# A change to a kernel

A Trainium2 kernel in raw Bass. Each change is traced through the code before it is run; then its result is given, and at the end why.

## The inputs

From the reference program:

~~~python
D_MODEL = 1024
BATCH = 1
SEQ = 512
DEPTH = 2
HEAD_DIM = 64
N_HEADS_A = 8
N_HEADS_B = 8
WIDTH_A = N_HEADS_A * HEAD_DIM
WIDTH_B = N_HEADS_B * HEAD_DIM
DILATED_CONFIGS = ((128, 1), (512, 4), (2048, 16))
SEG = 128
Q_BLOCK = 128
RET_HEADS = 4
RET_QK_DIM = D_MODEL // RET_HEADS
RET_V_DIM = 2 * D_MODEL // RET_HEADS
RET_CHUNK = 128
MLP_HIDDEN = 4 * D_MODEL
RMS_EPS = 1e-6
GN_EPS = 1e-6
EVEN_IN = 3 * WIDTH_A + 3 * WIDTH_B + N_HEADS_B
ODD_IN = 6 * D_MODEL
N_EVEN = (DEPTH + 1) // 2
N_ODD = DEPTH // 2
kernel_name = "hybrid_dilated_fox_retention_trunk"
_drawn_inputs = setup_inputs
def setup_inputs(seed: int = 0) -> dict:
    key = jax.random.key(seed)
    ks = jax.random.split(key, 12)
    f32 = jnp.float32
    out_scale = (2.0 * DEPTH) ** -0.5
    def dense(k, shape, fan_in, scale=1.0):
        return jax.random.normal(k, shape, f32) * (scale * fan_in ** -0.5)
    return {
        "x": jax.random.normal(ks[0], (BATCH, SEQ, D_MODEL), f32),
        "norm_mix_g": 1.0 + 0.02 * jax.random.normal(ks[1], (DEPTH, D_MODEL), f32),
        "norm_ffn_g": 1.0 + 0.02 * jax.random.normal(ks[2], (DEPTH, D_MODEL), f32),
        "even_w_in": dense(ks[3], (N_EVEN, D_MODEL, EVEN_IN), D_MODEL),
        "even_b_f": 2.0 + 0.5 * jax.random.normal(ks[4], (N_EVEN, N_HEADS_B), f32),
        "even_w_out": dense(ks[5], (N_EVEN, WIDTH_A + WIDTH_B, D_MODEL), WIDTH_A + WIDTH_B, out_scale),
        "odd_w_in": dense(ks[6], (N_ODD, D_MODEL, ODD_IN), D_MODEL),
        "odd_w_out": dense(ks[7], (N_ODD, 2 * D_MODEL, D_MODEL), 2 * D_MODEL, out_scale),
        "ffn_w_in": dense(ks[8], (DEPTH, D_MODEL, MLP_HIDDEN), D_MODEL),
        "ffn_w_out": dense(ks[9], (DEPTH, MLP_HIDDEN, D_MODEL), MLP_HIDDEN, out_scale),
        "final_g": 1.0 + 0.02 * jax.random.normal(ks[10], (D_MODEL,), f32),
    }
def setup_inputs(seed=0):
    import zlib
    import numpy as np
    out = dict(_drawn_inputs(seed))
    spreads = {}
    factors = {'norm_mix_g': 3.677, 'norm_ffn_g': 3.289, 'final_g': 2.927}
    for name, (base, spread) in spreads.items():
        noise = np.random.default_rng([zlib.crc32(name.encode()), seed]).standard_normal(out[name].shape)
        drawn = base * np.exp(spread * noise) if base else spread * noise
        out[name] = jnp.asarray(drawn.astype(out[name].dtype))
    for name, factor in factors.items():
        out[name] = (out[name] * factor).astype(out[name].dtype)
    return out
~~~

## The kernel

This version passes the check below. Parts that the changes do not touch are left out, as marked.

~~~python
from contextlib import ExitStack
import numpy as np
import concourse.bass as bass
from concourse import mybir
F32 = mybir.dt.float32
F32R = mybir.dt.float32r
BF16 = mybir.dt.bfloat16
ALU = mybir.AluOpType
ACT = mybir.ActivationFunctionType
P = 128
S = 512
D = 1024
TT = S // P
KT = D // P
HD = 64
WA = 512
NPAIR = 8
NHEAD = 16
NFOX = 8
RH = 4
RV = 512
HID = 4096
CHUNKS = HID // D
EPS = 1e-6
PASSES = ((0, 0), (0, 1), (1, 0))
NEG = -1e30
BIG = 3.0e38
PAN_E, PAN_M0, PAN_O, PAN_M1, PANELS = 0, 8, 24, 40, 56
JOB_E, JOB_M0, JOB_O, JOB_M1 = 0, 33, 97, 177
AEV_M0, AEV_O, AEV_M1 = 24, 56, 104
DEV_M0, DEV_O, DEV_M1 = 9, 41, 73
DEV_END = 105
E_PANELS = [("v", 0), ("qk", 0), ("qk", 1), ("qk", 2), ("v", 1), ("qk", 3), ("out", 0), ("out", 1)]
GATE_JOB = 4
def e_first_job(n):
    return 4 * n + (1 if n >= 1 else 0)
def e_job_of(pair, which):
    panel = {0: 1, 1: 2, 2: 3, 3: 5}[pair // 2]
    return e_first_job(panel) + 2 * (pair % 2) + which
def e_aev(job):
    return job + 1 if job < GATE_JOB else job
STEP_AFTER = {7: [0], 8: [1], 9: [2], 10: [3], 11: [4], 12: [5], 13: [6], 14: [7], 15: [None],
              19: [8], 21: [9], 22: [10], 23: [11], 24: [12, 13, 14, 15, None]}
UNITS = ((3,), (2, 0), (1,))
ORDER = (3, 2, 0, 1)
OFF = {3: 0, 2: 512, 0: 896, 1: 1024}
# ... lines 47 to 58 left out
TURN_AFTER_JOB = {16: 3, 24: 7}
def trunk(nc, x_in, norm_mix_g, norm_ffn_g, even_w_in, even_b_f, even_w_out, odd_w_in, odd_w_out,
# ... lines 61 to 69 left out
    with ExitStack() as ctx:
        def sb(name, shape, dt=F32):
            return ctx.enter_context(nc.sbuf_tensor(name, shape, dt))
        def sem(name):
            return ctx.enter_context(nc.semaphore(name))
        slots = [[sb(f"w_{part}{s}", [P, 8, 512], F32R) for part in ("hi", "lo")] for s in range(2)]
        raw = sb("raw", [P, 4, 2, 512])
        x = sb("x", [P, TT, D])
        hT = [sb(f"hT_{part}", [P, KT, S], F32R) for part in ("hi", "lo")]
# ... lines 79 to 81 left out
        ident = sb("ident", [P, P])
# ... lines 83 to 86 left out
        bias_f = sb("bias_f", [NFOX, 1])
# ... lines 88 to 103 left out
        delta = arena[:, 8960:9472]
        lncount = arena[:, 9472:9984]
# ... lines 106 to 108 left out
        causal = table[:, 0, 0:P]
        xn = arena[:, 4096:6144].rearrange("p (s n) -> p s n", s=2)
        junk = arena[:, 6656:7680]
        relu_sb = arena[:, 0:1024].rearrange("p (s n) -> p s n", s=2)
# ... lines 113 to 118 left out
        ATT_OFF = (0, 512, 896, 1152)
# ... lines 120 to 122 left out
        bank = [ctx.enter_context(nc.psum_tensor(f"bank{i}", [P, 512], F32)) for i in range(8)]
        raw_landed = [sem(f"raw_landed{c}") for c in range(4)]
        hi_split = sem("hi_split")
        lo_split = sem("lo_split")
        job_done = sem("job_done")
        aev = sem("aev")
        dev = sem("dev")
        x_landed = [sem(f"x_landed{t}") for t in range(TT)]
        const_landed = sem("const_landed")
        wf_landed = sem("wf_landed")
        gain_landed = sem("gain_landed")
        decay_landed = sem("decay_landed")
        consts_made = sem("consts_made")
# ... lines 136 to 141 left out
        xn_ready = sem("xn_ready")
        xnT_done = sem("xnT_done")
        hT_hi = sem("hT_hi")
        hT_lo = sem("hT_lo")
# ... lines 146 to 183 left out
        block = ctx.enter_context(nc.Block())
        @block.sync
        def _(sp):
            for t in range(TT):
                sp.dma_start(x[:, t, :], x_tiles[t]).then_inc(x_landed[t], 16)
            def quarter(n, c, srcs):
                if not (isinstance(n, int) and n == 0):
                    sp.wait_ge(lo_split, 4 * n + c - 3)
                for e, src in enumerate(srcs):
                    dst = raw[:, c, e, :]
                    if len(src.shape) == 3:
                        dst = dst.rearrange("p (w n) -> p w n", w=2)
                    sp.dma_start(dst, src).then_inc(raw_landed[c], 16)
            def plain(w, r0, c0):
                return [w[bass.ds(r0 + P * k, P), bass.ds(c0, 512)] for k in range(KT)]
            def query_key(w, c0, width):
                return [w[P * k:P * k + P, bass.ds(c0, 2 * width)].rearrange("p (w n) -> p w n", w=2)[:, :, 0:256]
                        for k in range(KT)]
            def panel(n, srcs):
                for c in range(4):
                    quarter(n, c, srcs[2 * c:2 * c + 2])
            def e_panel(n):
                kind, i = E_PANELS[n]
                if kind == "v":
                    return plain(w_even, 0, 3 * WA * i + 2 * WA)
                if kind == "qk":
                    return query_key(w_even, 3 * WA * (i // 2) + 256 * (i % 2), WA)
                return plain(w_eout, 0, 512 * i)
            panel(0, e_panel(0))
            for ap, src in ((ident, c_ident), (causal, c_causal), (delta, c_delta), (lncount, c_lncount),
                            (bias_f[:, :], even_b_f.rearrange("a f -> f a"))):
                with nc.allow_non_contiguous_dma(reason="eight biases, one a partition"):
                    sp.dma_start(ap if ap is not ident else ident[:, :], src).then_inc(const_landed, 16)
            sp.dma_start(wf[:, :, :], w_even[:, 6 * WA:6 * WA + NFOX].rearrange("(k p) n -> p k n", p=P)
                         ).then_inc(wf_landed, 16)
            for n in range(1, PAN_M0):
                panel(n, e_panel(n))
            def mlp(layer, base, c):
                w1, w2 = ffn_w_in[layer], ffn_w_out[layer]
                for e in range(2):
                    panel(base + 4 * c + e, plain(w1, 0, 1024 * c + 512 * e))
                for e in range(2):
                    panel(base + 4 * c + 2 + e, plain(w2, 1024 * c, 512 * e))
            with sp.Fori(0, CHUNKS) as c:
                mlp(0, PAN_M0, c)
            def head_qk(h):
                v = w_odd[:, 0:2 * D].rearrange("r (w n) -> r w n", w=2)
                return [v[P * k:P * k + P, :, bass.ds(256 * h, 256)] for k in range(KT)]
            def head_out(h):
                return [w_oout[bass.ds(512 * h + P * c, P), 512 * f:512 * f + 512] for c in range(4) for f in range(2)]
# ... lines 234 to 250 left out
        def _(pe):
            def job(parity, stat, mov, slot_waits, kts=KT, first=None):
                for k in range(kts):
                    slot_waits(k)
                    for n, (a, b) in enumerate(PASSES):
                        mm = pe.matmul(bank[parity][:, :] if first is None else bank[parity][0:first, :],
                                       stat(k, a), mov(k, b),
                                       start=(k == 0 and n == 0), stop=(k == kts - 1 and n == 2))
                mm.then_inc(job_done, 1)
            def nowait(k):
                pass
            def quarter_wait(n):
                def w(k):
                    if k % 2 == 0:
                        pe.wait_ge(lo_split, 4 * n + k // 2 + 1)
                return w
            def turn_xn(norm):
                for t in range(TT):
                    pe.wait_ge(xn_ready, 4 * norm + t + 1)
                    for b in range(2):
                        if t == 3:
                            pe.wait_ge(hT_lo, 8 * norm + b + 1)
                        dst = bank[2 + 2 * (t % 3) + b]
                        for k in range(4):
                            mm = pe.transpose(dst[:, P * k:P * k + P], xn[:, t % 2, P * (4 * b + k):P * (4 * b + k) + P],
                                              ident[:, :])
                        mm.then_inc(xnT_done, 1)
                pe.wait_ge(hT_lo, 8 * (norm + 1))
            pe.wait_ge(const_landed, 16 * 5)
            turn_xn(0)
            def scores_unit(h, u):
                q = 3 * h + u
                ready = ((4 * h - 1), 4 * h, 4 * h + 1)[u]
                if ready > 0:
                    pe.wait_ge(logit_ready, ready)
                if u == 0:
                    pair = h // 2
                    pe.wait_ge(aev, e_aev(e_job_of(pair, 1)))
                dst = bank[2 + q % 2]
                col = 0
                rows = slice(HD * (h % 2), HD * (h % 2) + HD)
                st = (h // 2) % 2
                fox = h >= 8
                for tb in UNITS[u]:
                    n = P * (tb + 1)
                    mm = pe.matmul(dst[:, col:col + n], qk_sb[rows, st, 0, P * tb:P * tb + P],
                                   qk_sb[rows, st, 1, 0:n], start=True, stop=not fox)
                    if fox:
                        mm = pe.matmul(dst[:, col + n - P:col + n], ident_bf[:, :], causal_bf[:, :],
                                       start=False, stop=True)
                    col += n
                mm.then_inc(score_done, 1)
            def turn_prob(h, u):
                q = 3 * h + u
# ... lines 305 to 332 left out
            def turn_output(pair):
                pe.wait_ge(o_norm, pair + 1)
                if pair:
                    pe.wait_ge(oT_lo, pair)
                for t in range(TT):
                    mm = pe.transpose(bank[7][:, P * t:P * t + P], o_sb[:, P * t:P * t + P], ident[:, :])
                mm.then_inc(oT_done, 1)
            def attention(j):
                for h, g, pair in attention_steps(j):
                    if pair is not None:
                        turn_output(pair)
                    for u in range(3):
                        if h is not None:
                            scores_unit(h, u)
                        if g is not None:
                            turn_prob(g, u)
                    if g is not None:
                        gather_values(g)
                if j in TURN_AFTER_JOB:
                    turn_output(TURN_AFTER_JOB[j])
            def e_job_free(j):
                if j < 2:
                    return
                p = j - 2
                if p == GATE_JOB:
                    pe.wait_ge(dev, 1)
                elif p < 25:
                    pe.wait_ge(aev, e_aev(p))
                else:
                    pe.wait_ge(dev, 1 + p - 24)
            pe.wait_ge(consts_made, 2)
            for n, (kind, i) in enumerate(E_PANELS):
                w = slots[n % 2]
                for q in range(4):
                    j = e_first_job(n) + q
                    e_job_free(j)
                    waits = quarter_wait(n) if q == 0 else nowait
                    if kind == "v":
                        job(j % 2, lambda k, a: hT[a][:, k, P * q:P * q + P], lambda k, b: w[b][:, k, :], waits)
                    elif kind == "qk":
                        c = 256 * (q % 2) + P * (q // 2)
                        job(j % 2, lambda k, a: w[a][:, k, c:c + P], lambda k, b: hT[b][:, k, :], waits)
                    else:
                        def both(k, waits=waits, j=j):
                            waits(k)
                            if j == e_first_job(6):
                                pe.wait_ge(oT_lo, k + 1)
                        job(j % 2, lambda k, a: oT[a][:, k, P * q:P * q + P], lambda k, b: w[b][:, k, :], both)
                    attention(j)
                if n == 0:
                    e_job_free(GATE_JOB)
                    pe.wait_ge(wf_lo, 1)
                    job(GATE_JOB % 2, lambda k, a: wf_split[a][:, k, :], lambda k, b: hT[b][:, k, :], nowait,
                        first=NFOX)
            def mlp(c, pan, jobs, avs, dvs):
                for j in range(8):
                    w = slots[j // 4]
                    if j < 2:
                        pe.wait_ge(dev, dvs + 8 * c - 1 + j)
                    else:
                        pe.wait_ge(aev, avs + 8 * c + j - 1)
                    waits = quarter_wait(pan + 4 * c + j // 4) if j % 4 == 0 else nowait
                    col = P * (j % 4)
                    job((jobs + j) % 2, lambda k, a: w[a][:, k, col:col + P], lambda k, b: hT[b][:, k, :], waits)
                for q in range(8):
                    w = slots[q // 4]
                    if q < 2:
                        pe.wait_ge(aev, avs + 8 * c + 7 + q)
                    else:
                        pe.wait_ge(dev, dvs + 8 * c + q - 1)
                    waits = quarter_wait(pan + 4 * c + 2 + q // 4) if q % 4 == 0 else nowait
                    def both(k, waits=waits, q=q):
                        waits(k)
                        if q == 0:
                            pe.wait_ge(hid_lo, (avs_hid[jobs]) + 8 * c + k + 1)
                    t = q % 4
                    job((jobs + q) % 2, lambda k, a: hid[a][:, k, P * t:P * t + P], lambda k, b: w[b][:, k, :], both)
            avs_hid = {JOB_M0: 0, JOB_M1: 32}
            turn_xn(1)
            with pe.Fori(0, CHUNKS) as c:
                mlp(c, PAN_M0, JOB_M0, AEV_M0, DEV_M0)
            turn_xn(2)
            def r_free(h, stage, q):
                if stage == "qk":
                    if q < 2:
                        pe.wait_ge(aev, AEV_O + 12 * h - 1 + q)
                    else:
                        pe.wait_ge(aev, AEV_O + 12 * h + q - 1)
                elif stage == "out":
                    if q < 2:
                        pe.wait_ge(aev, AEV_O + 12 * h + q + (-1 if isinstance(h, int) else 3))
                    else:
                        pe.wait_ge(dev, DEV_O + 8 * (h - 1) + q - 1)
                elif stage == "v":
                    if q < 2 and not (isinstance(h, int) and h == 0):
                        pe.wait_ge(dev, DEV_O + 8 * (h - 1) + 7 + q)
                    else:
                        pe.wait_ge(aev, AEV_O + 12 * h + 3 + q)
                else:
                    pe.wait_ge(aev, AEV_O + 12 * h + 7 + q)
            def r_qk(h, n, s):
                w = slots[s]
                for q in range(4):
                    r_free(h, "qk", q)
                    job((JOB_O + q) % 2, lambda k, a: w[a][:, k, P * q:P * q + P], lambda k, b: hT[b][:, k, :],
                        quarter_wait(n) if q == 0 else nowait)
            def r_vg(h, n, s, stage):
                w = slots[s]
                for q in range(4):
                    r_free(h, stage, q)
                    job((JOB_O + q) % 2, lambda k, a: hT[a][:, k, P * q:P * q + P], lambda k, b: w[b][:, k, :],
                        quarter_wait(n) if q == 0 else nowait)
            def r_scores(h):
                for s in range(4):
                    if s == 0:
                        pe.wait_ge(aev, AEV_O + 12 * h + 4)
                    if s >= 2:
                        pe.wait_ge(att_ready, 4 * h + s - 1)
                    n = S - P * s
                    for w in range(2):
                        mm = pe.matmul(bank[2 + s % 2][:, 0:n], rk_sb[:, w, P * s:P * s + P],
                                       rq_sb[:, w, P * s:S], start=(w == 0), stop=(w == 1))
                    mm.then_inc(rs_done, 1)
            def r_values(h):
                pe.wait_ge(aev, AEV_O + 12 * h + 8)
                for t in range(4):
                    pe.wait_ge(att_ready, 4 * h + t + 1)
                    for s in range(t + 1):
                        o = ATT_OFF[s] + P * (t - s)
                        mm = pe.matmul(bank[4 + t][:, :], att[:, o:o + P], v_sb[:, s, :],
                                       start=(s == 0), stop=(s == t))
                    mm.then_inc(ro_done, 1)
            def r_turn(h):
                for k in range(4):
                    if k >= 2:
                        pe.wait_ge(yT_lo, 4 * h + k - 1)
                    for t in range(4):
                        if k == 0:
                            pe.wait_ge(y_ready, 4 * h + t + 1)
                        mm = pe.transpose(bank[2 + k % 2][:, P * t:P * t + P], y_sb[:, t, P * k:P * k + P], ident[:, :])
                    mm.then_inc(yT_done, 1)
            def r_out(h, n, s, at):
                w = [slots[s][b][:, :, :].rearrange("p (k f) n -> p k (f n)", f=2) for b in range(2)]
                for q in range(8):
                    r_free(at, "out", q)
                    f, t = q // 4, q % 4
                    def waits(k, q=q):
                        if q == 0:
                            pe.wait_ge(lo_split, 4 * n + k + 1)
                            pe.wait_ge(yT_lo, 4 * h + k + 1)
                    job((JOB_O + q) % 2, lambda k, a: yT[a][:, k, P * t:P * t + P],
                        lambda k, b: w[b][:, k, 512 * f:512 * f + 512], waits, kts=4)
            r_qk(0, PAN_O, 0)
            r_vg(0, PAN_O + 1, 1, "v")
            r_scores(0)
            r_vg(0, PAN_O + 2, 0, "g")
# ... lines 489 to 496 left out
                r_values(h)
            r_turn(RH - 1)
            r_out(RH - 1, PAN_O + 15, 1, RH)
            turn_xn(3)
            with pe.Fori(0, CHUNKS) as c:
                mlp(c, PAN_M1, JOB_M1, AEV_M1, DEV_M1)
        @block.scalar
        def _(act):
            def split(n, c, slot, first_job=None):
                if first_job is not None:
                    act.wait_ge(job_done, first_job)
                act.wait_ge(raw_landed[c], 32 * n + 32)
                nc.scalar.activation(slots[slot][0][:, 2 * c:2 * c + 2, :], raw[:, c], ACT.Copy).then_inc(hi_split, 1)
            def square_sum(norm, t):
                if norm == 0:
                    act.wait_ge(x_landed[t], 16)
                else:
                    act.wait_ge(dev, (DEV_M0, DEV_O, DEV_M1, DEV_END)[norm - 1] - 3 + t)
                if norm >= 1 or t >= 1:
                    act.wait_ge(ss_ready, 4 * norm + t)
                nc.scalar.activation(junk, x[:, t, :], ACT.Square, accum_out=ssum[:, t:t + 1]).then_inc(ss_ready, 1)
            def hT_parts(norm, t):
                for b in range(2):
                    act.wait_ge(xnT_done, 8 * norm + 2 * t + b + 1)
                    nc.scalar.activation(hT[0][:, 4 * b:4 * b + 4, P * t:P * t + P],
                                         bank[2 + 2 * (t % 3) + b][:, :].rearrange("p (k n) -> p k n", k=4),
                                         ACT.Copy).then_inc(hT_hi, 1)
            def norm_tiles(norm):
                for t in range(TT):
                    square_sum(norm, t)
                    if t >= 1 and norm < 4:
                        hT_parts(norm, t - 1)
                if norm < 4:
                    hT_parts(norm, TT - 1)
            for t in range(TT):
                square_sum(0, t)
                if t >= 1:
                    hT_parts(0, t - 1)
                split(0, t, 0)
            hT_parts(0, TT - 1)
            act.wait_ge(wf_landed, 16)
            nc.scalar.activation(wf_split[0][:, :, :], wf[:, :, :], ACT.Copy).then_inc(wf_hi, 1)
            def exps(h, tbs):
                for tb in tbs:
                    c = ORDER.index(tb)
                    act.wait_ge(logit_ready, 4 * h + c + 1)
                    n = P * (tb + 1)
                    v = prob[:, h % 2, OFF[tb]:OFF[tb] + n]
                    pair, k = h // 2, 2 * tb + h % 2
                    nc.scalar.activation(v, v, ACT.Exp, bias=negmax[:, h % 2, c:c + 1], scale=-1.0,
                                         accum_out=den[:, pair % 2, k:k + 1]).then_inc(prob_ready, 1)
            def attention(j):
                for h, g, pair in attention_steps(j):
                    if pair is not None:
                        output_hi(pair)
                    if h is not None:
                        exps(h, (3, 2, 0))
                    if g is not None:
                        act.wait_ge(ptT_done, 3 * g + 3)
                        nc.scalar.activation(probT[:, OFF[1]:OFF[1] + 256], bank[4 + (3 * g + 2) % 2][:, 0:256],
                                             ACT.Copy).then_inc(pt_c, 1)
                    if h is not None:
                        exps(h, (1,))
                if j in TURN_AFTER_JOB:
                    output_hi(TURN_AFTER_JOB[j])
            def output_hi(pair):
                act.wait_ge(oT_done, pair + 1)
                nc.scalar.activation(oT[0][:, pair, :], bank[7][:, :], ACT.Copy).then_inc(oT_hi, 1)
            for n, (kind, i) in enumerate(E_PANELS):
                for q in range(4):
# ... lines 567 to 576 left out
                    if kind == "qk":
                        pair, which = 2 * i + q // 2, q % 2
                        act.wait_ge(job_done, j + 1)
                        if pair >= 2:
                            act.wait_ge(score_done, 6 * (pair - 1))
                        nc.scalar.activation(qk_sb[:, pair % 2, which, :], bank[j % 2][:, :], ACT.Copy,
                                             scale=HD ** -0.5 if which == 0 else 1.0).then_inc(aev, 1)
                    if not late:
                        attention(j)
                if n == 0:
                    act.wait_ge(gate_abs, 1)
                    nc.scalar.activation(gate[:, 2, :], gate[:, 1, :], ACT.Exp, scale=-1.0).then_inc(gate_exp, 1)
                    act.wait_ge(gate_exp, 1)
                    nc.scalar.activation(gate[:, 1, :], gate[:, 2, :], ACT.Ln, bias=1.0).then_inc(gate_ln, 1)
            def mlp(c, pan, jobs, hids, last=False):
                for j in range(8):
                    n = 4 * c + j // 4
                    split(pan + n + 1, j % 4, (j // 4 + 1) % 2, jobs + 16 * c + j if j % 4 == 0 else None)
                    act.wait_ge(job_done, jobs + 16 * c + j + 1)
                    nc.scalar.activation(relu_sb[:, j % 2, :], bank[(jobs + j) % 2][:, :], ACT.Relu).then_inc(aev, 1)
                    act.wait_ge(sq_ready, hids + 8 * c + j + 1)
                    nc.scalar.activation(hid[0][:, j, :], sq_sb[:, j % 2, :], ACT.Copy).then_inc(hid_hi, 1)
                for q in range(8):
                    if not (last and q >= 4):
                        n = 4 * c + 2 + q // 4
                        split(pan + n + 1, q % 4, (q // 4 + 1) % 2, jobs + 16 * c + 8 + q if q % 4 == 0 else None)
            norm_tiles(1)
            with act.Fori(0, CHUNKS) as c:
                mlp(c, PAN_M0, JOB_M0, 0)
            norm_tiles(2)
            def r_evac(h, n, s, stage, jobs):
                for q in range(4):
                    split(n + 1, q, 1 - s, jobs if q == 0 else None)
                    act.wait_ge(job_done, jobs + q + 1)
                    src = bank[(JOB_O + q) % 2][:, :]
                    if stage == "qk":
                        dst = (rq_sb if q < 2 else rk_sb)[:, q % 2, :]
                    else:
                        dst = (v_sb if stage == "v" else y_sb)[:, q, :]
                    nc.scalar.activation(dst, src, ACT.Silu if stage == "g" else ACT.Copy).then_inc(aev, 1)
            def r_scale(h):
                for t in range(4):
                    act.wait_ge(gn_r, 4 * h + t + 1)
                    act.wait_ge(y_part, 4 * h + t + 1)
                    nc.scalar.activation(y_sb[:, t, :], y_sb[:, t, :], ACT.Copy,
                                         scale=gn_rstd[:, t:t + 1]).then_inc(y_ready, 1)
            def r_turn(h):
                for k in range(4):
                    act.wait_ge(yT_done, 4 * h + k + 1)
                    nc.scalar.activation(yT[0][:, k, :], bank[2 + k % 2][:, :], ACT.Copy).then_inc(yT_hi, 1)
            def r_out_split(n, s, jobs):
                for c in range(4):
                    split(n + 1, c, 1 - s, jobs if c == 0 else None)
# ... lines 630 to 641 left out
            r_turn(RH - 1)
            r_out_split(PAN_O + 15, 1, JOB_O + 72)
            norm_tiles(3)
            with act.Fori(0, CHUNKS - 1) as c:
                mlp(c, PAN_M1, JOB_M1, 32)
            mlp(CHUNKS - 1, PAN_M1, JOB_M1, 32, last=True)
            norm_tiles(4)
        @block.vector
        def _(dve):
            def split(n, c, slot):
                dve.wait_ge(hi_split, 4 * n + c + 1)
                nc.vector.tensor_tensor(slots[slot][1][:, 2 * c:2 * c + 2, :], raw[:, c],
                                        slots[slot][0][:, 2 * c:2 * c + 2, :].bitcast(F32),
                                        ALU.subtract).then_inc(lo_split, 1)
            def variance(norm, t):
                dve.wait_ge(ss_ready, 4 * norm + t + 1)
                nc.vector.tensor_scalar(var[:, t:t + 1], ssum[:, t:t + 1], 1.0 / D, EPS, ALU.mult,
                                        ALU.add).then_inc(var_ready, 1)
            def normed(norm, t):
                if t == 0:
                    dve.wait_ge(gain_landed, 16 * (norm + 1))
                dve.wait_ge(rstd_ready, 4 * norm + t + 1)
                if norm < 4 and t >= 2:
                    dve.wait_ge(xnT_done, 8 * norm + 2 * (t - 2) + 2)
                if norm == 4 and t >= 2:
                    dve.wait_ge(out_saved[t % 2], 16)
                nc.vector.scalar_tensor_tensor(out=xn[:, t % 2, :], in0=x[:, t, :], scalar=rstd[:, t:t + 1],
                                               in1=gain[:, :], op0=ALU.mult, op1=ALU.mult).then_inc(xn_ready, 1)
            def hT_parts(norm, t):
                for b in range(2):
                    dve.wait_ge(hT_hi, 8 * norm + 2 * t + b + 1)
                    hi = hT[0][:, 4 * b:4 * b + 4, P * t:P * t + P].bitcast(F32)
                    nc.vector.tensor_tensor(hT[1][:, 4 * b:4 * b + 4, P * t:P * t + P],
                                            bank[2 + 2 * (t % 3) + b][:, :].rearrange("p (k n) -> p k n", k=4),
                                            hi, ALU.subtract).then_inc(hT_lo, 1)
            def residual(parity, f, t, jobs_done):
                dve.wait_ge(job_done, jobs_done)
                v = x[:, t, 512 * f:512 * f + 512]
                nc.vector.tensor_tensor(v, bank[parity][:, :], v, ALU.add).then_inc(dev, 1)
            def norm_tiles(norm, last_residual=None):
                for t in range(TT):
                    if last_residual is not None:
                        last_residual(t)
                    variance(norm, t)
                    normed(norm, t)
                    if t >= 1 and norm < 4:
                        hT_parts(norm, t - 1)
                if norm < 4:
                    hT_parts(norm, TT - 1)
            for t in range(TT):
                variance(0, t)
                normed(0, t)
                if t >= 1:
                    hT_parts(0, t - 1)
                split(0, t, 0)
            hT_parts(0, TT - 1)
            dve.wait_ge(const_landed, 16 * 5)
            nc.vector.tensor_copy(ident_bf[:, :], ident[:, :]).then_inc(consts_made, 1)
            nc.vector.tensor_copy(causal_bf[:, :], causal).then_inc(consts_made, 1)
            dve.wait_ge(wf_hi, 1)
            nc.vector.tensor_tensor(wf_split[1][:, :, :], wf[:, :, :], wf_split[0][:, :, :].bitcast(F32),
# ... lines 703 to 724 left out
            def copy_probT(g, u):
                dve.wait_ge(ptT_done, 3 * g + u + 1)
                o = OFF[UNITS[u][0]]
                nc.vector.tensor_copy(probT[:, o:o + 512], bank[4 + (3 * g + u) % 2][:, :]).then_inc(pt_ab, 1)
# ... lines 729 to 742 left out
            def output_lo(pair):
                dve.wait_ge(oT_hi, pair + 1)
                nc.vector.tensor_tensor(oT[1][:, pair, :], bank[7][:, :], oT[0][:, pair, :].bitcast(F32),
                                        ALU.subtract).then_inc(oT_lo, 1)
            def attention(j):
                for h, g, pair in attention_steps(j):
                    if pair is not None:
                        output_lo(pair)
                    for u in range(3):
                        if h is not None:
                            logits(h, u)
                        if g is not None and u < 2:
                            copy_probT(g, u)
                    if g is not None and g % 2 == 1:
                        normalise(g // 2)
                if j in TURN_AFTER_JOB:
                    output_lo(TURN_AFTER_JOB[j])
# ... lines 760 to 787 left out
            def mlp(c, pan, jobs, avs, hids, norm=None):
                for j in range(8):
                    split(pan + 4 * c + j // 4 + 1, j % 4, (j // 4 + 1) % 2)
                    dve.wait_ge(hid_lo, hids + 8 * c + j - 1) if (hids or j >= 2 or not isinstance(c, int)) else None
                    dve.wait_ge(aev, avs + 8 * c + j + 1)
                    nc.vector.tensor_tensor(sq_sb[:, j % 2, :], relu_sb[:, j % 2, :], relu_sb[:, j % 2, :],
                                            ALU.mult).then_inc(sq_ready, 1)
                    dve.wait_ge(hid_hi, hids + 8 * c + j + 1)
                    nc.vector.tensor_tensor(hid[1][:, j, :], sq_sb[:, j % 2, :], hid[0][:, j, :].bitcast(F32),
                                            ALU.subtract).then_inc(hid_lo, 1)
                for q in range(8):
                    if not (norm == 4 and q >= 4):
                        split(pan + 4 * c + 3 + q // 4, q % 4, (q // 4 + 1) % 2)
                    residual((jobs + q) % 2, q // 4, q % 4, jobs + 16 * c + 8 + q + 1)
                    if norm is not None and q >= 4:
                        t = q % 4
                        variance(norm, t)
                        normed(norm, t)
                        if t >= 1 and norm < 4:
                            hT_parts(norm, t - 1)
                if norm is not None and norm < 4:
                    hT_parts(norm, TT - 1)
# ... lines 810 to 813 left out
            def r_split(n, s):
                for c in range(4):
                    split(n + 1, c, 1 - s)
            def r_decay(h, table_row):
                for s in range(4):
                    n = S - P * s
                    dve.wait_ge(rs_done, 4 * h + s + 1)
                    nc.vector.tensor_tensor(att[:, ATT_OFF[s]:ATT_OFF[s] + n], bank[2 + s % 2][:, 0:n],
                                            table_row(n), ALU.mult).then_inc(att_ready, 1)
            def r_norm(h):
                def stats(t):
                    nc.vector.bn_stats(gn_stats[:, t, :], bank[4 + t][:, :]).then_inc(gn_st, 1)
                def aggregate(t):
                    nc.vector.bn_aggr(gn_mv[:, t, :], gn_stats[:, t, :]).then_inc(gn_ag, 1)
# ... lines 828 to 848 left out
            def r_turn(h):
                for k in range(4):
                    dve.wait_ge(yT_hi, 4 * h + k + 1)
                    nc.vector.tensor_tensor(yT[1][:, k, :], bank[2 + k % 2][:, :], yT[0][:, k, :].bitcast(F32),
                                            ALU.subtract).then_inc(yT_lo, 1)
            def r_out(n, s, jobs, norm=None):
                for q in range(8):
                    if q % 2 == 0:
                        split(n + 1, q // 2, 1 - s)
                    residual((JOB_O + q) % 2, q // 4, q % 4, jobs + q + 1)
                    if norm is not None and q >= 4:
                        t = q % 4
                        variance(norm, t)
                        normed(norm, t)
                        if t >= 1:
                            hT_parts(norm, t - 1)
                if norm is not None:
                    hT_parts(norm, TT - 1)
# ... lines 867 to 887 left out
        def _(pool):
            nc.gpsimd.memset(half_neg[:, :], -0.5).then_inc(half_made, 1)
            def load_gain(norm):
                if norm:
                    pool.wait_ge(xn_ready, 4 * norm)
                pool.dma_start(gain[:, :], gains[norm].to_broadcast([P, D])).then_inc(gain_landed, 16)
            def inv_std(norm):
                for t in range(TT):
                    pool.wait_ge(var_ready, 4 * norm + t + 1)
                    nc.gpsimd.tensor_tensor(rstd[:, t:t + 1], var[:, t:t + 1], half_neg[:, :],
                                            ALU.pow).then_inc(rstd_ready, 1)
            load_gain(0)
            pool.wait_ge(half_made, 1)
            inv_std(0)
            load_gain(1)
            for h in range(8):
                if h == 0:
                    pool.wait_ge(consts_made, 2)
                if h >= 2:
                    pool.wait_ge(logit_ready, 4 * (h - 1))
                nc.gpsimd.tensor_scalar(table[:, h % 2, :], delta, -(2.0 ** -(h + 1)), None,
                                        ALU.mult).then_inc(table_tmp, 1)
                pool.wait_ge(table_tmp, h + 1)
                nc.gpsimd.tensor_tensor(table[:, h % 2, :], table[:, h % 2, :], lncount, ALU.add).then_inc(table_ready, 1)
                if h == 1:
                    pool.wait_ge(negc_ready, 1)
                    pool.dma_start(negc_dram, negc).then_inc(negc_saved, 16)
            pool.wait_ge(negc_saved, 16)
            for h in range(8, 16):
                pool.wait_ge(logit_ready, 4 * (h - 1))
                pool.dma_start(table[:, h % 2, :], negc_dram[h - 8:h - 7, :].to_broadcast([P, S])
                               ).then_inc(bias_landed[h % 2], 16)
            inv_std(1)
            load_gain(2)
            pool.dma_start(decay, c_decay).then_inc(decay_landed, 16)
            inv_std(2)
            load_gain(3)
            def gn_inv_std(h):
                for t in range(4):
                    pool.wait_ge(gn_v, 4 * h + t + 1)
                    nc.gpsimd.tensor_tensor(gn_rstd[:, t:t + 1], gn_var[:, t:t + 1], half_neg[:, :],
                                            ALU.pow).then_inc(gn_r, 1)
            with pool.Fori(0, RH) as h:
                gn_inv_std(h)
            inv_std(3)
            load_gain(4)
            inv_std(4)
_INS = ["x", "norm_mix_g", "norm_ffn_g", "even_w_in", "even_b_f", "even_w_out", "odd_w_in", "odd_w_out",
# ... lines 936 to 940 left out
    causal = np.where(np.arange(P)[None, :] > p, NEG, 0.0).astype(np.float32)
    dist = p + (S - P) - j
    count = (dist >= 0) * ((dist <= 128) * 1 + (dist % 4 == 0) + (dist % 16 == 0))
    lncount = np.where(count > 0, np.log(np.maximum(count, 1)), NEG).astype(np.float32)
# ... lines 945 to 950 left out
def kernel(**inputs):
# ... lines 952 to 955 left out
    for name, a in [(n, inputs[n]) for n in _INS] + list(constants().items()):
        a = np.ascontiguousarray(a)
        arrays[f"in_{name}"] = a
        args.append(nc.dram_tensor(f"in_{name}", a.shape, mybir.dt.from_np(a.dtype), kind="ExternalInput").ap())
    args.append(nc.dram_tensor("out_0", (1, S, D), F32, kind="ExternalOutput").ap())
    negc_dram = nc.dram_tensor("negc_dram", (NFOX, S), F32, kind="Internal").ap()
# ... lines 962 to 965 left out
~~~

## The check

Each version is built for the chip and then run in the instruction-level simulator with its race detector on. The run must end, and the outputs must be finite and agree with the reference within bounds. A version can fail by a data race, a semaphore race, a deadlock, NaN or inf, wrong values, a read of memory that it has not written, or a refusal by the build. The simulator fills memory that was never written with NaN and refuses most reads of bytes that still belong to an earlier tile. The race detector takes semaphore waits and drains, with what follows from them, as order. Queue order serves between TensorE's matmuls and transposes, except in the row-tile case below; on another engine it does not order a compute instruction's write after an earlier compute instruction's read, whatever the distance. It also counts as data races, when nothing orders them, two engines on one PSUM bank and 32-partition quadrant, reads included; two matmuls from different row tiles of one tiling mode into one bank and quadrant; and two Pool instructions in which different Q7 cores both read or both write the same 16 partitions, the cores being counted from each operand's start partition. A wait on an engine's compute instruction covers its earlier compute instructions. Most reads of SBUF or PSUM bytes last written under another tensor's name are refused, padding included.

## Change 1, to the kernel above

~~~diff
--- before.py
+++ after.py
@@ -264,20 +264,35 @@
                     if k % 2 == 0:
                         pe.wait_ge(lo_split, 4 * n + k // 2 + 1)
                 return w
-            def turn_xn(norm):
-                for t in range(TT):
-                    pe.wait_ge(xn_ready, 4 * norm + t + 1)
-                    for b in range(2):
-                        if t == 3:
-                            pe.wait_ge(hT_lo, 8 * norm + b + 1)
-                        dst = bank[2 + 2 * (t % 3) + b]
-                        for k in range(4):
-                            mm = pe.transpose(dst[:, P * k:P * k + P], xn[:, t % 2, P * (4 * b + k):P * (4 * b + k) + P],
-                                              ident[:, :])
-                        mm.then_inc(xnT_done, 1)
-                pe.wait_ge(hT_lo, 8 * (norm + 1))
+            def turn_xn(norm, t):
+                pe.wait_ge(xn_ready, 4 * norm + t + 1)
+                for b in range(2):
+                    if t >= 2:
+                        pe.wait_ge(hT_lo, 8 * norm + 2 * (t - 2) + b + 1)
+                    dst = bank[4 + 2 * (t % 2) + b]
+                    for k in range(4):
+                        mm = pe.transpose(dst[:, P * k:P * k + P],
+                                          xn[:, t % 2, P * (4 * b + k):P * (4 * b + k) + P], ident[:, :])
+                    mm.then_inc(xnT_done, 1)
+            def first_panel(norm, n, slot):
+                w = slots[slot]
+                turn_xn(norm, 2)
+                for half in range(2):
+                    pe.wait_ge(hT_lo, 8 * norm + 4 * half + 4)
+                    for q in range(4):
+                        if half == 0 and q == 2:
+                            turn_xn(norm, 3)
+                        c = 256 * half
+                        for k in range(KT):
+                            if half == 0 and q == 0 and k % 2 == 0:
+                                pe.wait_ge(lo_split, 4 * n + k // 2 + 1)
+                            for i, (a, b) in enumerate(PASSES):
+                                mm = pe.matmul(bank[q][:, c:c + 256], w[a][:, k, P * q:P * q + P],
+                                               hT[b][:, k, c:c + 256],
+                                               start=(k == 0 and i == 0), stop=(k == KT - 1 and i == 2))
+                        if half == 1:
+                            mm.then_inc(job_done, 1)
             pe.wait_ge(const_landed, 16 * 5)
-            turn_xn(0)
             def scores_unit(h, u):
                 q = 3 * h + u
                 ready = ((4 * h - 1), 4 * h, 4 * h + 1)[u]
@@ -291,6 +306,8 @@
                 rows = slice(HD * (h % 2), HD * (h % 2) + HD)
                 st = (h // 2) % 2
                 fox = h >= 8
+                if h == 8 and u == 0:
+                    pe.wait_ge(consts_made, 2)
                 for tb in UNITS[u]:
                     n = P * (tb + 1)
                     mm = pe.matmul(dst[:, col:col + n], qk_sb[rows, st, 0, P * tb:P * tb + P],
@@ -360,13 +377,16 @@
                     pe.wait_ge(aev, e_aev(p))
                 else:
                     pe.wait_ge(dev, 1 + p - 24)
-            pe.wait_ge(consts_made, 2)
             for n, (kind, i) in enumerate(E_PANELS):
                 w = slots[n % 2]
                 for q in range(4):
                     j = e_first_job(n) + q
                     e_job_free(j)
                     waits = quarter_wait(n) if q == 0 else nowait
+                    if n == 0:
+                        for t in ((0, 1), (2,), (3,), ())[q]:
+                            turn_xn(0, t)
+                        pe.wait_ge(hT_lo, 2 * (q + 1))
                     if kind == "v":
                         job(j % 2, lambda k, a: hT[a][:, k, P * q:P * q + P], lambda k, b: w[b][:, k, :], waits)
                     elif kind == "qk":
@@ -378,14 +398,18 @@
                             if j == e_first_job(6):
                                 pe.wait_ge(oT_lo, k + 1)
                         job(j % 2, lambda k, a: oT[a][:, k, P * q:P * q + P], lambda k, b: w[b][:, k, :], both)
+                        if i == 1 and q in (1, 2):
+                            turn_xn(1, q - 1)
                     attention(j)
                 if n == 0:
                     e_job_free(GATE_JOB)
                     pe.wait_ge(wf_lo, 1)
                     job(GATE_JOB % 2, lambda k, a: wf_split[a][:, k, :], lambda k, b: hT[b][:, k, :], nowait,
                         first=NFOX)
-            def mlp(c, pan, jobs, avs, dvs):
-                for j in range(8):
+            def mlp(c, pan, jobs, avs, dvs, first=None, last=None):
+                if first is not None:
+                    first_panel(first, pan, 0)
+                for j in range(0 if first is None else 4, 8):
                     w = slots[j // 4]
                     if j < 2:
                         pe.wait_ge(dev, dvs + 8 * c - 1 + j)
@@ -407,11 +431,13 @@
                             pe.wait_ge(hid_lo, (avs_hid[jobs]) + 8 * c + k + 1)
                     t = q % 4
                     job((jobs + q) % 2, lambda k, a: hid[a][:, k, P * t:P * t + P], lambda k, b: w[b][:, k, :], both)
+                    if last is not None and q in (5, 6):
+                        turn_xn(last, q - 5)
             avs_hid = {JOB_M0: 0, JOB_M1: 32}
-            turn_xn(1)
-            with pe.Fori(0, CHUNKS) as c:
+            mlp(0, PAN_M0, JOB_M0, AEV_M0, DEV_M0, first=1)
+            with pe.Fori(1, CHUNKS - 1) as c:
                 mlp(c, PAN_M0, JOB_M0, AEV_M0, DEV_M0)
-            turn_xn(2)
+            mlp(CHUNKS - 1, PAN_M0, JOB_M0, AEV_M0, DEV_M0, last=2)
             def r_free(h, stage, q):
                 if stage == "qk":
                     if q < 2:
@@ -482,7 +508,9 @@
                             pe.wait_ge(yT_lo, 4 * h + k + 1)
                     job((JOB_O + q) % 2, lambda k, a: yT[a][:, k, P * t:P * t + P],
                         lambda k, b: w[b][:, k, 512 * f:512 * f + 512], waits, kts=4)
-            r_qk(0, PAN_O, 0)
+                    if isinstance(at, int) and q in (6, 7):
+                        turn_xn(3, q - 6)
+            first_panel(2, PAN_O, 0)
             r_vg(0, PAN_O + 1, 1, "v")
             r_scores(0)
             r_vg(0, PAN_O + 2, 0, "g")
@@ -497,8 +525,8 @@
                 r_values(h)
             r_turn(RH - 1)
             r_out(RH - 1, PAN_O + 15, 1, RH)
-            turn_xn(3)
-            with pe.Fori(0, CHUNKS) as c:
+            mlp(0, PAN_M1, JOB_M1, AEV_M1, DEV_M1, first=3)
+            with pe.Fori(1, CHUNKS) as c:
                 mlp(c, PAN_M1, JOB_M1, AEV_M1, DEV_M1)
         @block.scalar
         def _(act):
@@ -519,7 +547,7 @@
                 for b in range(2):
                     act.wait_ge(xnT_done, 8 * norm + 2 * t + b + 1)
                     nc.scalar.activation(hT[0][:, 4 * b:4 * b + 4, P * t:P * t + P],
-                                         bank[2 + 2 * (t % 3) + b][:, :].rearrange("p (k n) -> p k n", k=4),
+                                         bank[4 + 2 * (t % 2) + b][:, :].rearrange("p (k n) -> p k n", k=4),
                                          ACT.Copy).then_inc(hT_hi, 1)
             def norm_tiles(norm):
                 for t in range(TT):
@@ -588,12 +616,13 @@
                     nc.scalar.activation(gate[:, 2, :], gate[:, 1, :], ACT.Exp, scale=-1.0).then_inc(gate_exp, 1)
                     act.wait_ge(gate_exp, 1)
                     nc.scalar.activation(gate[:, 1, :], gate[:, 2, :], ACT.Ln, bias=1.0).then_inc(gate_ln, 1)
-            def mlp(c, pan, jobs, hids, last=False):
+            def mlp(c, pan, jobs, hids, last=False, first=False):
                 for j in range(8):
+                    parity = j if first and j < 4 else (jobs + j) % 2
                     n = 4 * c + j // 4
                     split(pan + n + 1, j % 4, (j // 4 + 1) % 2, jobs + 16 * c + j if j % 4 == 0 else None)
                     act.wait_ge(job_done, jobs + 16 * c + j + 1)
-                    nc.scalar.activation(relu_sb[:, j % 2, :], bank[(jobs + j) % 2][:, :], ACT.Relu).then_inc(aev, 1)
+                    nc.scalar.activation(relu_sb[:, j % 2, :], bank[parity][:, :], ACT.Relu).then_inc(aev, 1)
                     act.wait_ge(sq_ready, hids + 8 * c + j + 1)
                     nc.scalar.activation(hid[0][:, j, :], sq_sb[:, j % 2, :], ACT.Copy).then_inc(hid_hi, 1)
                 for q in range(8):
@@ -601,14 +630,15 @@
                         n = 4 * c + 2 + q // 4
                         split(pan + n + 1, q % 4, (q // 4 + 1) % 2, jobs + 16 * c + 8 + q if q % 4 == 0 else None)
             norm_tiles(1)
-            with act.Fori(0, CHUNKS) as c:
+            mlp(0, PAN_M0, JOB_M0, 0, first=True)
+            with act.Fori(1, CHUNKS) as c:
                 mlp(c, PAN_M0, JOB_M0, 0)
             norm_tiles(2)
             def r_evac(h, n, s, stage, jobs):
                 for q in range(4):
                     split(n + 1, q, 1 - s, jobs if q == 0 else None)
                     act.wait_ge(job_done, jobs + q + 1)
-                    src = bank[(JOB_O + q) % 2][:, :]
+                    src = bank[q if isinstance(h, int) and stage == "qk" else (JOB_O + q) % 2][:, :]
                     if stage == "qk":
                         dst = (rq_sb if q < 2 else rk_sb)[:, q % 2, :]
                     else:
@@ -642,7 +672,8 @@
             r_turn(RH - 1)
             r_out_split(PAN_O + 15, 1, JOB_O + 72)
             norm_tiles(3)
-            with act.Fori(0, CHUNKS - 1) as c:
+            mlp(0, PAN_M1, JOB_M1, 32, first=True)
+            with act.Fori(1, CHUNKS - 1) as c:
                 mlp(c, PAN_M1, JOB_M1, 32)
             mlp(CHUNKS - 1, PAN_M1, JOB_M1, 32, last=True)
             norm_tiles(4)
@@ -672,7 +703,7 @@
                     dve.wait_ge(hT_hi, 8 * norm + 2 * t + b + 1)
                     hi = hT[0][:, 4 * b:4 * b + 4, P * t:P * t + P].bitcast(F32)
                     nc.vector.tensor_tensor(hT[1][:, 4 * b:4 * b + 4, P * t:P * t + P],
-                                            bank[2 + 2 * (t % 3) + b][:, :].rearrange("p (k n) -> p k n", k=4),
+                                            bank[4 + 2 * (t % 2) + b][:, :].rearrange("p (k n) -> p k n", k=4),
                                             hi, ALU.subtract).then_inc(hT_lo, 1)
             def residual(parity, f, t, jobs_done):
                 dve.wait_ge(job_done, jobs_done)
~~~

### Trace

1. The hunks, in order.
 - PE `turn_xn(norm, t)`: now one tile per call, banks 4 to 7 in place of 2 to 7; waits `xn_ready`, `hT_lo`; increments `xnT_done`. The closing `pe.wait_ge(hT_lo, 8 * (norm + 1))` goes.
 - PE `first_panel(norm, n, slot)`: new; banks 0 to 3, two column halves; waits `hT_lo`, `lo_split`; increments `job_done` in half 1.
 - `turn_xn(0)` before the panels is removed.
 - `scores_unit`: `consts_made` wait moved to h == 8, u == 0.
 - Panel 0 loop: turns of tiles (0, 1), (2), (3) before jobs q = 0, 1, 2; then wait `hT_lo` 2*(q+1).
 - Out panel 1: `turn_xn(1, 0)` and `turn_xn(1, 1)` after q = 1, 2.
 - PE `mlp`: `first`, `last`; turns after q = 5, 6; first and last trips peeled.
 - `r_out`: turns of norm 3 after q = 6, 7 when `at` is an int; `first_panel(2, PAN_O, 0)` replaces `r_qk(0, PAN_O, 0)`; M1 peeled.
 - ACT and DVE `hT_parts`: banks 4 + 2*(t%2) + b. ACT `mlp`, `r_evac`: bank q for first panels; trips peeled.

2. Bank agreement. PE writes `bank[4 + 2 * (t % 2) + b]`; ACT and DVE `hT_parts` read the same index. Tile 2 reuses the banks of tile 0 and waits `8 * norm + 2 * (t - 2) + b + 1`: for norm 0, `hT_lo` 1 and 2, the DVE subtractions of tile 0, which themselves follow ACT's `hT_hi`. Reuse is ordered on both readers.

3. Panel 0 on PE, first trip. n = 0, q = 0, j = 0. `e_job_free(0)` returns at `if j < 2`. Then `turn_xn(0, 0)` waits `xn_ready` 1, `turn_xn(0, 1)` waits `xn_ready` 2, giving `xnT_done` 4. Then `pe.wait_ge(hT_lo, 2 * (q + 1))` is 2. Then the job, with `waits = quarter_wait(n) if q == 0 else nowait`: at k = 0, 2, 4, 6 it waits `lo_split` 1, 2, 3, 4. Only after that job does q = 1 call `turn_xn(0, 2)`.

4. Question: can `lo_split` reach 4 while PE is still inside job 0? The DVE startup loop is untouched by the diff:
 `variance(0, t)`, `normed(0, t)`, `if t >= 1: hT_parts(0, t - 1)`, `split(0, t, 0)`.
 - t = 0: `normed` gives `xn_ready` 1; `split(0, 0, 0)` waits `hi_split` 1 and gives `lo_split` 1.
 - t = 1: `xn_ready` 2; `hT_parts(0, 0)` waits `hT_hi` 1, 2 and gives `hT_lo` 2; split gives `lo_split` 2.
 - t = 2: `normed` waits `xnT_done` 2, met; `hT_parts(0, 1)` waits `hT_hi` 3, 4, fed by `xnT_done` 3, 4 from `turn_xn(0, 1)`, met; `lo_split` 3.
 - t = 3: `normed` waits `xnT_done` 2*(1)+2 = 4, met; `xn_ready` 4. Next is `hT_parts(0, 2)`, which waits `hT_hi` 0 + 4 + 0 + 1 = 5. Only after it comes `split(0, 3, 0)`, the fourth `lo_split` increment.

5. Who gives `hT_hi` 5? ACT's loop, also untouched: `square_sum(0, t)`, `hT_parts(0, t - 1)`, `split(0, t, 0)`. At t = 3 it runs `hT_parts(0, 2)`, whose first line is `act.wait_ge(xnT_done, 8 * norm + 2 * t + b + 1)` = 5. The fifth `xnT_done` comes from `turn_xn(0, 2)`, b = 0. On PE that call is at q = 1, behind job 0 in program order.

6. The cycle with numbers. PE in job 0 at k = 6: waits `lo_split` 4, value 3. DVE at t = 3: waits `hT_hi` 5, value 4. ACT at t = 3: waits `xnT_done` 5, value 4. The PE instruction that would raise `xnT_done` follows the PE wait. ACT's `split(0, 3, 0)` is likewise behind its stuck `hT_parts`, so `hi_split` stays at 3.

7. Is there any other increment that could free it? `lo_split` is incremented only in DVE's `split`, on one in-order stream; the next split in that stream is the one behind the wait. `hT_hi` is incremented only in ACT's `hT_parts`; `xnT_done` only in `turn_xn`. The Trainium skill's overview page says that each engine has its own instruction stream and program counter, and that engines meet only through semaphores; a PE wait therefore holds the later transposes. Its TensorE page lets only LDWEIGHTS be pulled ahead, with MATMULs kept in program order, and a transpose is a MATMUL there. No schedule escapes. In the earlier version all four turns preceded the panel, so `xnT_done` reached 8 before any `lo_split` wait; moving the calls made the cycle.

8. The moved `consts_made` wait. `ident_bf` and `causal_bf` are read by PE only under `if fox`, in `scores_unit`, first at h = 8; the wait stands at h == 8, u == 0, ahead of that use. The plain `ident` is covered by `const_landed` 80. Nothing lost there. `attention_steps` is partly left out, but heads rise through `STEP_AFTER`.

9. `first_panel` accumulation. Half 0 closes with `stop` in columns 0 to 255; half 1 starts again in the same bank at columns 256 to 511. `start` clears bits over the bank, not data, by the PSUM page, and half 0 is already summed. Values survive. Evacuation on ACT waits `job_done`, which appears only in half 1.

10. Removed waits at `first_panel`. PE `mlp` formerly waited `dev` for j < 2; now `range(4, 8)` skips it. Question: is bank 0 free at q = 0? For norm 2, the last `mlp` residual is q = 7, bank (33 + 7) % 2 = 0, and DVE runs it after `hT_parts(2, 1)` and one more split. PE waits `xn_ready` 11, `hT_lo` 17, 18, then 20, then `lo_split` 97, the split at q = 4. All of these precede `residual` q = 7 on DVE. So the k = 0 matmul writes bank 0 with nothing ordering it after that read: a PSUM race. Norm 3 repeats it, (97 + 7) % 2 = 0, with `lo_split` complete at q = 6. Norm 1 has job 32, bank 0, with its `residual` after `hT_parts(1, 1)`; the call site is left out.

11. Correction of scope for step 10: bank 1 is safe, since its residual (t = 2) precedes `hT_parts` of tile 1, and `hT_lo` 20 covers it. Only bank 0 is exposed.

12. Trip counts. PE M0: 0, Fori 1 to 2, then 3; ACT M0: 0, then 1 to 3; M1 on PE 0, then 1 to 3. They agree with CHUNKS = 4.

13. Weighing. Two faults: the cycle in panel 0 (steps 3 to 7), certain on every schedule and met at startup, and the bank 0 race (step 10), which lies in later phases the run cannot reach. `logits`, `normalise`, `gather_values` and the other left-out parts play no role in the first. The forecast is that the run stops with PE at `lo_split` 4, ACT at `xnT_done` 5 and DVE at `hT_hi` 5, reported as a deadlock.

Verdict before the run: it deadlocks (chance of passing: 2 in 100).

### Result

The version deadlocked.

~~~text
DeadlockException: Deadlock detected!
simulate(): machine quiescent with 39 timeline(s) still parked — deadlock:
  core 0 I-6372: parked on SemWait { wait: SyncWait { sync_type: semaphore, id: 125, ant_name: Some("xnT_done"), wait_mode: sem_ge_imm, wait_value: Some(5), wait_reg: None }, receive_overhead_ns: 8 }
  core 0 I-7543: parked on SemWait { wait: SyncWait { sync_type: semaphore, id: 126, ant_name: Some("hT_hi"), wait_mode: sem_ge_imm, wait_value: Some(5), wait_reg: None }, receive_overhead_ns: 7 }
[cut]
~~~

## Trying a fix

Steps 5 and 6 found it: the printed waits for `xnT_done` 5 and `hT_hi` 5 are ACT and DVE; the cut hides PE's. Tile 2 must turn before job 0, and tile 3 before `e_job_free(2)`. Step 10's bank 0 race in `first_panel` needs a `dev` wait.

~~~diff
--- before.py
+++ after.py
@@ -278,4 +278,5 @@
                 w = slots[slot]
                 turn_xn(norm, 2)
+                pe.wait_ge(dev, (DEV_M0, DEV_O, DEV_M1)[norm - 1])
                 for half in range(2):
                     pe.wait_ge(hT_lo, 8 * norm + 4 * half + 4)
@@ -385,5 +386,5 @@
                     waits = quarter_wait(n) if q == 0 else nowait
                     if n == 0:
-                        for t in ((0, 1), (2,), (3,), ())[q]:
+                        for t in ((0, 1, 2), (3,), (), ())[q]:
                             turn_xn(0, t)
                         pe.wait_ge(hT_lo, 2 * (q + 1))
~~~

Tile 2 now raises `xnT_done` to 6 before job 0 needs `lo_split` 4; tile 3 raises it to 8 before `e_job_free(2)` needs ACT's first `aev`, which otherwise would make a second cycle. The `dev` waits 9, 41 and 73 cover the last residual reads, and those need only tiles 0 and 1 turned. The main remaining risk is a left-out buffer alias or call site in the later phases. Chance of passing: 85 in 100.

The patched version passed the check.

The pass shows that the patched startup ends and raises no race; the patched version was not run on a chip. The patch cures the cycle and keeps tile 3 between jobs, but gives up turning tile 2 after job 0. The `dev` wait was not tested alone, so bank 0's race is not proven by a run. The forecast's `aev` claim, and the call sites behind 9, 41 and 73, rest partly on left-out lines.

## Why change 1 failed

A job placed ahead of a transpose may wait only for what the other engines reach without that transpose. The rule follows from the code's waits and from the Trainium skill's overview page, by which each engine has its own instruction stream. Before change 1, `turn_xn(0)` issued all four tiles ahead of every job.

For bank 0, where none of the remaining waits comes after the last read, one that does must be added. Before change 1, `pe.wait_ge(hT_lo, 8 * (norm + 1))` at the end of `turn_xn` did this at all three first panels, and `mlp` also waited on `dev` for j < 2. Step 10 names only the `dev` wait, but `r_qk`, which opened the panel after norm 2, had none.

A chip would hang too: the waits of panel 0 are unsatisfiable on any schedule.

The trace in hindsight. The forecast of a deadlock was right, and steps 4 to 6 decided it. Step 13's "Two faults" is short: `e_job_free(2)` before `turn_xn(0, 3)` likely made a further cycle, which the trace did not examine. That rests on the left-out evacuation of job 0 and was not run.

The bank 0 race of step 10 holds for norm 2 if DVE's left-out call for the last `mlp` trip passes `norm=2`. The pass bears that out, since PE waits for `xn_ready` 9 between jobs q = 5 and q = 6 of that trip. Then `lo_split` 97 to 100 and `hT_lo` 20 are all reached before the q = 7 residual. The failing run stopped before it, and no run had the cycle cured without the `dev` wait. Step 8's "only under `if fox`" cannot be checked without the left-out body of `turn_prob`; the pass shows only that the moved `consts_made` wait does no harm.

To carry over. When transposes move from ahead of a matmul job to between jobs, list for each wait in the job, and for each bank-free wait before a moved transpose, what the other engines must finish first in their own unchanged order, and check that none of it needs a transpose still to be issued.
